# A change to a kernel

A Trainium2 kernel in raw Bass. Each change is traced through the code before it is run; then its result is given, and at the end why.

## The inputs

From the reference program:

~~~python
D_MODEL = 1024
BATCH = 1
SEQ = 512
DEPTH = 1
GRID_W = 64
CTX_LEN = 256
D_CONV = 512
CONV_W = 3
D_RWKV = 512
HEAD_SIZE = 64
N_RWKV_HEADS = D_RWKV // HEAD_SIZE
D_MIX = D_CONV + D_RWKV
D_DECAY_LORA = 64
D_AAA_LORA = 64
D_GATE_LORA = 128
COL_SIZES = (D_CONV, D_CONV, D_CONV, D_RWKV, D_RWKV, D_RWKV, D_GATE_LORA, D_DECAY_LORA, D_DECAY_LORA, D_AAA_LORA, D_AAA_LORA)
COL_SPLITS = (512, 1024, 1536, 2048, 2560, 3072, 3200, 3264, 3328, 3392)
D_IN_PROJ = 3 * D_CONV + 3 * D_RWKV + D_GATE_LORA + 2 * D_DECAY_LORA + 2 * D_AAA_LORA
N_KEYS = 128
N_EXPERTS = N_KEYS * N_KEYS
PEER_HEADS = 8
PEER_TOPK = 16
D_QUERY = 256
D_HALF = D_QUERY // 2
PEER_CHUNK = 128
NORM_EPS = 1e-6
LNX_EPS = 64e-5
kernel_name = 'hybrid_conv_rwkv7_peer_dit_layer'
_drawn_inputs = setup_inputs
def setup_inputs(seed: int = 0) -> dict:
    key = jax.random.key(seed)
    ks = jax.random.split(key, 25)
    L, D = DEPTH, D_MODEL
    def nrm(k, shape, s):
        return jax.random.normal(k, shape, jnp.float32) * s
    return {
        'x': nrm(ks[0], (BATCH, SEQ, D), 1.0),
        'c': nrm(ks[1], (BATCH, D), 1.0),
        'ctx': nrm(ks[2], (BATCH, CTX_LEN, D), 1.0),
        'c_ctx': nrm(ks[3], (D,), 1.0),
        'w_mod': nrm(ks[4], (L, D, 6 * D), 0.5 * D ** -0.5),
        'b_mod': nrm(ks[5], (L, 6 * D), 0.01),
        'norm_gains': 1.0 + nrm(ks[6], (L, 4, D), 0.05),
        'w_in': nrm(ks[7], (L, D, D_IN_PROJ), D ** -0.5),
        'w_out': nrm(ks[8], (L, D_MIX, D), D_MIX ** -0.5),
        'conv_w': nrm(ks[9], (L, CONV_W, D_CONV), CONV_W ** -0.5),
        'tshift_mu': jax.random.uniform(ks[10], (L, 2, 3, D_RWKV), jnp.float32, 0.0, 0.5),
        'decay_w0': jax.random.uniform(ks[11], (L, 2, D_RWKV), jnp.float32, -6.0, 0.0),
        'decay_w2': nrm(ks[12], (L, 2, D_DECAY_LORA, D_RWKV), 0.5 * D_DECAY_LORA ** -0.5),
        'iclr_a0': nrm(ks[13], (L, 2, D_RWKV), 0.5),
        'iclr_a2': nrm(ks[14], (L, 2, D_AAA_LORA, D_RWKV), 0.5 * D_AAA_LORA ** -0.5),
        'gate_w2': nrm(ks[15], (L, D_GATE_LORA, D_RWKV), D_GATE_LORA ** -0.5),
        'k_k': 0.85 + nrm(ks[16], (L, D_RWKV), 0.05),
        'k_a': 1.0 + nrm(ks[17], (L, D_RWKV), 0.05),
        'r_k': nrm(ks[18], (L, N_RWKV_HEADS, HEAD_SIZE), 0.1),
        'lnx_g': 1.0 + nrm(ks[19], (L, D_RWKV), 0.05),
        'lnx_b': nrm(ks[20], (L, D_RWKV), 0.01),
        'peer_wq': nrm(ks[21], (L, D, PEER_HEADS * D_QUERY), D ** -0.5),
        'peer_subkeys': nrm(ks[22], (L, PEER_HEADS, 2, N_KEYS, D_HALF), D_HALF ** -0.5),
        'peer_u': nrm(ks[23], (L, N_EXPERTS, D), D ** -0.5),
        'peer_v': nrm(ks[24], (L, N_EXPERTS, D), D ** -0.5),
    }
def setup_inputs(seed=0):
    import zlib
    import numpy as np
    out = dict(_drawn_inputs(seed))
    spreads = {}
    factors = {'lnx_b': 5.396}
    for name, (base, spread) in spreads.items():
        noise = np.random.default_rng([zlib.crc32(name.encode()), seed]).standard_normal(out[name].shape)
        drawn = base * np.exp(spread * noise) if base else spread * noise
        out[name] = __import__('jax').numpy.asarray(drawn.astype(out[name].dtype))
    for name, factor in factors.items():
        out[name] = (out[name] * factor).astype(out[name].dtype)
    return out
~~~

## The kernel

This version passes the check below. Parts that the changes do not touch are left out, as marked.

~~~python
import concourse.bass as bass
from concourse import mybir
from contextlib import ExitStack
F32 = mybir.dt.float32
U32 = mybir.dt.uint32
ALU = mybir.AluOpType
ACT = mybir.ActivationFunctionType
AX = mybir.AxisListType
P = 128
D = 1024
KT = D // P
T = 512
# ... lines 13 to 52 left out
def _layer(nc, stack, x, c, ctx_in, c_ctx, w_mod, b_mod, norm_gains, w_in, w_out, conv_w, tshift_mu,
# ... lines 54 to 60 left out
    class Cut:
        def __init__(self, at, end=ARENA):
            self.at, self.end = at, end
        def __call__(self, *shape):
# ... lines 65 to 72 left out
            elif len(shape) == 3:
                a = a.rearrange("p (a b c) -> p a b c", b=shape[1], c=shape[2])
            elif len(shape) == 4:
# ... lines 76 to 94 left out
    hT = cut(KT, TT)
    wring = cut(3, KT, P)
    s3 = cut.at
    ctxn = cut(NTC, D)
    wm = [cut(KT, w) for _, w in MOD_SLABS[:-1]]
# ... lines 100 to 104 left out
    cc = cut(2, KT)
    ccs = cut(2, KT)
    ssq = cut(8)
    rstd = cut(8)
    tab = cut(KT, 2)
# ... lines 110 to 112 left out
    silb = cut(KT, DT)
    sq = cut(D)
    wm.append(cut(KT, MOD_SLABS[-1][1]))
# ... lines 116 to 197 left out
    cut.at += 2 * D + KT * DT
# ... lines 199 to 210 left out
    h2T0 = cut(KT, P)
# ... lines 212 to 227 left out
    wq_early = arena[:, s3 + 8 * D:s3 + 24 * D].rearrange("p (h k n) -> p h k n", k=KT, n=2 * P)
# ... lines 229 to 351 left out
    mixer_output = sem("mixer_output")
# ... lines 353 to 391 left out
    wmod_v = w_mod[0].rearrange("(p k) n -> p k n", k=KT)
# ... lines 393 to 476 left out
    def out_products(t, bank, h, ks):
        for k in ks:
            a = (yconv if k < PAIRS else gate)[:, k % PAIRS, P * t:P * t + P]
            m = nc.tensor.matmul(psum[bank + h][:, :], a, wo[:, k, 512 * h:512 * h + 512], start=k == 0, stop=k == KT - 1)
        return m
# ... lines 482 to 706 left out
    def scalar4(act, conv_copy):
        def copies(mm, i, which):
# ... lines 709 to 718 left out
            elif (cb, i) == (2, 3):
# ... lines 720 to 816 left out
    def vector4(dve, conv_rows):
# ... lines 818 to 882 left out
        def do(m, nxt, chain):
# ... lines 884 to 915 left out
            elif 0 < p < PAIRS - 1 and b == 2:
# ... lines 917 to 933 left out
    def tensor4(pe, conv_product):
# ... lines 935 to 1066 left out
        def tail():
# ... lines 1068 to 1070 left out
            out_products(0, 0, 0, (0, 1))
            apply_chunk(NBLK - 1, 0)
            out_products(0, 0, 0, (2,))
            read_state(NBLK - 1, 1)
            out_products(0, 0, 0, (3,))
# ... lines 1076 to 1078 left out
            out_products(0, 0, 0, (4,))
            read_state(NBLK - 1, 2)
            out_products(0, 0, 0, (5,))
            apply_chunk(NBLK - 1, 2)
            out_products(0, 0, 0, (6,))
            read_state(NBLK - 1, 3)
            pe.wait_ge(y_moved, 2 * (PAIRS - 1))
            out_products(0, 0, 1, (0,))
# ... lines 1087 to 1116 left out
    def sync5(sp):
# ... lines 1118 to 1143 left out
        sp.wait_ge(mixer_output, NT)
# ... lines 1145 to 1179 left out
    def square_first_outputs(act):
        act.wait_ge(halves_made, 1)
        nc.scalar.activation(H2N0[:, 0:512], psum[0][:, :], ACT.Square, accum_out=stats5[:, 0:1]).then_inc(square_sums, 1)
        act.wait_ge(mixer_output, 1)
# ... lines 1184 to 1187 left out
    def square_outputs(act, t, bank):
        act.wait_ge(mixer_output, t + 1)
        src = psum_all[:, 512 * bank:512 * bank + D]
        if t:
            act.wait_ge(norm1_scalar, 4 * t)
            nc.scalar.activation(H2N[:, t, :], src, ACT.Identity)
        i = nc.scalar.activation(out_tile if t else H2N0, src, ACT.Square, accum_out=stats5[:, 4 * t:4 * t + 1])
        i.then_inc(norm1_scalar, 1)
        act.wait_ge(norm1_scalar, 4 * t + 1)
        if t:
            credit(act, mixer_moved, 1)
        nc.scalar.activation(stats5[:, 4 * t + 1:4 * t + 2], stats5[:, 4 * t:4 * t + 1], ACT.Sqrt, bias=eps[:, 0:1],
                             scale=1.0 / D).then_inc(norm1_scalar, 1)
# ... lines 1201 to 1327 left out
        sum_squares(dve, 4)
        scale_heads(dve, 4)
    def turn_rows(pe, t):
        for h in range(2):
            if t == 0:
                pe.wait_ge(h2_rows, 2 + h + 1)
            for k in range(4):
                m = nc.tensor.transpose(psum[h][:, P * k:P * k + P], norm_row(t)[:, P * (4 * h + k):P * (4 * h + k) + P], ident)
            m.then_inc(h2_transposed, 1)
    def project_out(t, bank):
        out_products(t, bank, 0, range(KT))
        out_products(t, bank, 1, range(KT)).then_inc(mixer_output, 1)
    def tensor5(pe):
        def subkeys(b):
            if b == 2:
                pe.wait_ge(subkeys_moved, 1)
            elif b == 3:
                pe.wait_ge(y_moved, 2 * PAIRS)
            for i in range(4):
                m = nc.tensor.transpose(psum[SUBKEY_BANKS[b]][:, P * i:P * i + P], skn[:, 4 * b + i], ident)
            m.then_inc(subkeys_transposed, 1)
        def queries(h):
            if h >= 2:
                pe.wait_ge(scores_moved, h - 1)
            if h == 0:
                pe.wait_ge(wq_first, 16)
            elif h == 1:
                pe.wait_ge(wq_low, 48)
            elif h == 4:
                pe.wait_ge(wq_high, 64)
            for a in range(2):
                for k in range(KT):
                    if (h, a) == (0, 0) and k in (0, 4):
                        pe.wait_ge(h2_columns, k // 4 + 1)
                    m = nc.tensor.matmul(QUERY_BANKS[h % 2][:, P * a:P * a + P], wq_early[:, h, k, P * a:P * a + P], h2T0[:, k],
                                         start=k == 0, stop=k == KT - 1)
            m.then_inc(queries_done, 1)
        def scores(h):
            pe.wait_ge(subkeys_moved, h // 2 + 1)
            pe.wait_ge(queries_moved, h + 1)
            for a in range(2):
                m = nc.tensor.matmul(QUERY_BANKS[h % 2][:, P * (2 + a):P * (3 + a)], qT[:, h % 2, P * a:P * a + P], skT[:, 2 * h + a],
                                     start=True, stop=True)
            m.then_inc(scores_done, 1)
        out_products(0, 0, 1, (1, 2, 3, 4, 5))
        pe.wait_ge(head_norm_vector, head_step(3, 6))
        pe.wait_ge(state_read_split, LAST)
        pe.wait_ge(y_from_state, 8 * PAIRS)
        nc.tensor.transpose(psum[4][:, 0:P], two_chunks(PAIRS - 1, 0), ident).then_inc(y_transposed, 1)
        out_products(0, 0, 1, (6,))
        pe.wait_ge(y_gated, 2 * PAIRS)
        out_products(0, 0, 0, (7,)).then_inc(halves_made, 1)
        out_products(0, 0, 1, (7,)).then_inc(mixer_output, 1)
        pe.wait_ge(cond_loaded, 48)
        pe.wait_ge(y_from_chunk, 8 * PAIRS)
        pe.wait_ge(y_moved, 2 * PAIRS - 1)
        for b in range(3):
            subkeys(b)
        for d in range(2):
            pe.wait_ge(back_scalar[d], NBS * NBLK)
        out_products(1, 6, 0, range(3))
        turn_rows(pe, 0)
        queries(0)
        scores(0)
        queries(1)
        for h in range(2, HEADS):
            queries(h)
            scores(h - 1)
            if h == 3:
                pe.wait_ge(head_norm_vector, head_step(4, 6))
                for t in range(1, NT):
                    m = nc.tensor.transpose(psum[1][:, P * (t - 1):P * t], two_chunks(PAIRS - 1, t), ident)
                m.then_inc(y_transposed, 1)
            elif h == 6:
                subkeys(3)
        scores(HEADS - 1)
        out_products(1, 6, 0, range(3, PAIRS))
        out_products(1, 6, 1, range(PAIRS))
        pe.wait_ge(y_gated, 2 * PAIRS + 2)
        out_products(1, 6, 0, range(PAIRS, KT))
# ... lines 1408 to 1414 stand in the diff
    V_LAG = 4
    LAST_HEAD = NT * HEADS - 1
    LAST_ROWS = [j for k in range(RING) for j in (RING + k, k)]
    MULTIPLIED = LAST_ROWS[1::2]
    SUMMED = [j for j in LAST_ROWS if j not in MULTIPLIED]
    PRODUCTS = NSL * LAST_HEAD + len(MULTIPLIED)
    tail_sum, tail_squares = arena[:, h2T_at:h2T_at + D], arena[:, h2T_at + D:h2T_at + 2 * D]
    def last_row(j):
        if j < RING:
            return v_ring[:, j], v_rows[j], 32 * LAST_HEAD + 16
        return u_ring[:, j - RING], u_rows[j - RING], 32 * LAST_HEAD + 48
    out_v = out[0].rearrange("(t p) d -> t p d", p=P)
    def tiles6(engine, body, tail):
        for t in range(NT):
            body(t, t == 0)
        tail()
    def late_head(t, h):
        if not isinstance(t, int) or t > 1:
            return None
        n = h - 5 if t == 0 else h + 3
        return n if 0 <= n < HEADS else None
    def sync6(sp):
        for t in range(NT - 1):
            sp.wait_ge(final_vector, 4 * t + 8)
            sp.dma_start(out_v[t], out_tile).then_inc(output_stored, 16)
        for h in range(2):
            sp.wait_ge(final_vector, 4 * (NT - 1) + 7 + 2 * h)
            sp.dma_start(out_v[NT - 1][:, 512 * h:512 * h + 512], out_tile[:, 512 * h:512 * h + 512]).then_inc(output_stored, 16)
        sp.wait_ge(output_stored, 16 * NT + 32)
    def pool6(pool):
        def gather(kind, g, hi, j, first):
            ring, table, sems, used = [(u_ring, peer_u[0], u_rows, dots), (v_ring, peer_v[0], v_rows, experts_added)][kind]
            if not (first and hi == 0 and j < RING):
                pool.wait_ge(used, NSL * g + j + 1 - RING)
            pool.indirect_dma_start(ring[:, j % RING, :], None, table,
                                    bass.IndirectOffsetOnAxis(ap=idx[:, hi % 4, j:j + 1].bitcast(U32), axis=0)
                                    ).then_inc(sems[j % RING], 16)
        def body(t, first):
            for h in range(HEADS):
                g = t * HEADS + h
                if first and h == 0:
                    pool.wait_ge(first_experts, 1)
                else:
                    pool.wait_ge(experts_chosen, g + 1)
                for j in range(NSL):
                    if first and (h, j) == (0, NSL // 2):
                        pool.wait_ge(experts_chosen, 1)
                    if first and h == 0 and j < RING and j % 2 == 0:
                        pool.wait_ge(queries_done, j // 2 + 1)
                    gather(0, g, h, j, first)
                    if first and h == 0:
                        if j >= 10 and j % 2 == 0:
                            pool.wait_ge(queries_done, j // 2)
                        if j >= 10:
                            gather(1, 0, 0, j - 10, True)
                        if j == NSL - 1:
                            pool.wait_ge(queries_done, HEADS)
                            gather(1, 0, 0, 6, True)
                            gather(1, 0, 0, 7, True)
                    elif first and h == 1:
                        if j >= RING + V_LAG:
                            gather(1, 0, 0, j - V_LAG, True)
                    elif j >= V_LAG:
                        gather(1, g - 1, (h - 1) % HEADS, j - V_LAG, False)
                    else:
                        gather(1, g - 2, (h - 2) % HEADS, NSL - V_LAG + j, False)
        def tail():
            for j in range(NSL - V_LAG, NSL):
                gather(1, LAST_HEAD - 1, HEADS - 2, j, False)
            for j in LAST_ROWS:
                if j < RING:
                    gather(1, LAST_HEAD, HEADS - 1, j, False)
                    continue
                pool.wait_ge(dots, NSL * LAST_HEAD + j + 1)
                row, landed, _ = last_row(j)
                pool.indirect_dma_start(row, None, peer_v[0],
                                        bass.IndirectOffsetOnAxis(ap=idx[:, (HEADS - 1) % 4, j:j + 1].bitcast(U32), axis=0)
                                        ).then_inc(landed, 16)
        tiles6(pool, body, tail)
    def scalar6(act):
        def diags(g, hp, js):
            for j in js:
                if not (isinstance(g, int) and g == 0 and j < 4):
                    act.wait_ge(experts_added, NSL * g + j - 3)
                nc.scalar.activation(diag[:, j % 4], ident, ACT.Identity, scale=expert_w[:, hp % 2, j:j + 1]).then_inc(weight_diagonals, 1)
        def diag_pairs(g, hp, js):
            for j in js:
                if j % 2 == 0:
                    act.wait_ge(experts_added, NSL * g + j - 2)
                i = nc.scalar.activation(diag[:, j % 4], ident, ACT.Identity, scale=expert_w[:, hp % 2, j:j + 1])
                if j % 2:
                    i.then_inc(weight_diagonals, 2)
        def last_diagonals():
            act.wait_ge(expert_weights, LAST_HEAD + 1)
            for k, j in enumerate(MULTIPLIED):
                act.wait_ge(experts_added, NSL * LAST_HEAD + k - 3)
                nc.scalar.activation(diag[:, k % 4], ident, ACT.Identity,
                                     scale=expert_w[:, LAST_HEAD % 2, j:j + 1]).then_inc(weight_diagonals, 1)
        def finish_last():
            t = NT - 1
            nc.scalar.activation(final_stats[:, 5:6], eps[:, 0:1], ACT.Sqrt)
            act.wait_ge(experts_added, PRODUCTS + 1)
            nc.scalar.activation(tail_squares, psum_all[:, 6 * 512:8 * 512], ACT.Square, accum_out=final_stats[:, 0:1]).then_inc(final_scalar, 1)
            act.wait_ge(final_scalar, 4 * t + 1)
            nc.scalar.activation(final_stats[:, 3:4], final_stats[:, 0:1], ACT.Sqrt, bias=eps[:, 0:1], scale=1.0 / D).then_inc(final_scalar, 1)
        def exps(g):
            act.wait_ge(experts_chosen, g + 1)
            act.wait_ge(probabilities, 2 * g)
            nc.scalar.activation(prob, top[:, g % 2], ACT.Exp, bias=neg_largest[:, g % 2:g % 2 + 1],
                                 accum_out=exp_sum[:, 0:1]).then_inc(probabilities_raised, 1)
        def take_outputs(t):
            act.wait_ge(experts_added, NSL * HEADS * (t + 1))
            act.wait_ge(output_stored, 16 * t + 16)
            nc.scalar.activation(out_tile, psum_all[:, 6 * 512:8 * 512], ACT.Identity).then_inc(final_scalar, 1)
            act.wait_ge(final_scalar, 4 * t + 1)
            act.wait_ge(final_vector, 4 * t + 4)
            for h in range(2):
                i = nc.scalar.activation(square_dump[:, 0:512], out_tile[:, 512 * h:512 * h + 512], ACT.Square,
                                         accum_out=final_stats[:, h:h + 1])
                i.then_inc(final_scalar, 1)
                if h == 0:
                    act.wait_ge(final_scalar, 4 * t + 2)
        def root_of_squares(t):
            act.wait_ge(final_vector, 4 * t + 5)
            nc.scalar.activation(final_stats[:, 3:4], final_stats[:, 2:3], ACT.Sqrt, bias=eps[:, 0:1], scale=1.0 / D).then_inc(final_scalar, 1)
        def late_query(i):
            act.wait_ge(late_queries, i + 1)
            nc.scalar.activation(qB[:, i % 2], LATE_QUERY_BANKS[i % 2][:, 0:3 * P], ACT.Identity).then_inc(late_queries_moved, 1)
        def late_scores(i):
            act.wait_ge(late_scores_done, i + 1)
            nc.scalar.activation(SC[:, 1:NT, i, :], v3(LATE_SCORE_BANKS[i % 2][:, 0:3 * P]), ACT.Identity).then_inc(late_scores_moved, 1)
        def body(t, first):
            for h in range(HEADS):
                g = t * HEADS + h
# ... lines 1549 to 1558 stand in the diff
                    square_rows(act, 2)
                    diags(1, 1, range(4, 8))
                    square_outputs(act, 3, 0)
                    diags(1, 1, range(8, 12))
                elif first and h == 3:
                    move_columns(act, 1)
                    move_columns(act, 2)
                    act.wait_ge(expert_weights, 3)
                    diags(2, 2, range(4))
                    square_rows(act, 3)
                    diags(2, 2, range(4, 12))
                elif late is not None:
                    act.wait_ge(expert_weights, g)
                    diags(g - 1, (h - 1) % HEADS, range(4))
                    late_query(2 * late)
                    diags(g - 1, (h - 1) % HEADS, range(4, 9))
                    late_scores(2 * late)
                    late_query(2 * late + 1)
                    diags(g - 1, (h - 1) % HEADS, range(9, 12))
                    if h == 1 and not first:
                        root_of_squares(t - 1)
                elif h or not first:
                    act.wait_ge(expert_weights, g)
                    diag_pairs(g - 1, (h - 1) % HEADS, range(8))
                    diag_pairs(g - 1, (h - 1) % HEADS, range(8, 12))
                    if h == 1 and not first:
                        root_of_squares(t - 1)
                if g + 1 < NT * HEADS:
                    exps(g + 1)
                nc.scalar.activation(final_stats[:, 6:7], eps[:, 0:1], ACT.Gelu)
                act.wait_ge(dots, NSL * (g + 1))
                if h == HEADS - 1 and t + 1 < NT:
                    nc.scalar.activation(h2cur, H2N[:, t + 1, :], ACT.Identity).then_inc(h2_current, 1)
                nc.scalar.activation(gelu_dot[:, h % 2], acts[:, h % 2], ACT.Gelu).then_inc(gelus, 1)
                if g and late is None and not (first and h < 4):
                    diag_pairs(g - 1, (h - 1) % HEADS, range(12, NSL))
                elif g and late is None:
                    diags(g - 1, (h - 1) % HEADS, range(12, NSL))
                    if first and h == 3:
                        move_columns(act, 3)
                elif g:
                    diags(g - 1, (h - 1) % HEADS, range(12, 14))
                    late_scores(2 * late + 1)
                    diags(g - 1, (h - 1) % HEADS, range(14, NSL))
                if h == 0 and first:
                    act.wait_ge(rows_finished, 9)
                    square_outputs(act, 1, 6)
                elif h == 0:
                    take_outputs(t - 1)
        def tail():
            last_diagonals()
            finish_last()
        tiles6(act, body, tail)
    def vector6(dve):
        NL = LINKS
        u16, p16 = i16.bitcast(U32), pos.bitcast(U32)
        def linked(g, n):
            dve.wait_ge(topk_links, NL * g + n)
        def key_scores(g, s):
            t, h = g // HEADS, g % HEADS
            return SC[:, t, 2 * h + s] if t else SC0[:, 2 * h + s]
        def best_keys(g):
            if g < HEADS:
                dve.wait_ge(scores_moved, g + 1)
            else:
                dve.wait_ge(late_scores_moved, 2 * (g % HEADS) + 2)
            for s in range(2):
                i = nc.vector.max(v16[s][:, 0:8], key_scores(g, s))
            i.then_inc(topk_links, 1)
        def keys_left(g):
            linked(g, 1)
            for s in range(2):
                nc.vector.max_index(u16[:, s, 0:8], v16[s][:, 0:8], key_scores(g, s))
                i = nc.vector.match_replace(scores_left[:, s], v16[s][:, 0:8], key_scores(g, s), -3.0e38)
            i.then_inc(topk_links, 1)
        def next_keys(g):
            linked(g, 2)
            for s in range(2):
                i = nc.vector.max(v16[s][:, 8:16], scores_left[:, s])
            i.then_inc(topk_links, 1)
# ... lines 1639 to 1724 left out
            step(nc.vector.max_index(p16[:, 0:8], top[:, 0, 0:8], cand[:, 0:FIRST_CAND]))
            numbers(0, FIRST_CAND).then_inc(first_experts, 1)
            nc.vector.tensor_scalar(neg_largest[:, 0:1], top[:, 0, 0:1], -1.0, None, ALU.mult)
            for s in range(2):
                i = nc.vector.match_replace(scores_left[:, s], v16[s][:, 0:8], key_scores(0, s), -3.0e38)
            step(i)
            for s in range(2):
                i = nc.vector.max(v16[s][:, 8:16], scores_left[:, s])
            step(i)
            places_of(1)
            pairs_of(ROWS)
            step(nc.vector.match_replace(cand_left[:, 0:NCAND], top[:, 0, 0:8], cand[:, 0:NCAND], -3.0e38))
            step(nc.vector.max(top[:, 0, 8:16], cand_left[:, 0:NCAND]))
            step(nc.vector.max_index(p16[:, 8:16], top[:, 0, 8:16], cand_left[:, 0:NCAND]))
            numbers(1, NCAND).then_inc(experts_chosen, 1)
            credit(dve, topk_links, NL - 1)
        TOPK_STEPS = (best_keys, keys_left, next_keys, next_places, key_numbers, candidates, best_pairs, pairs_left, next_pairs,
                      next_pair_places, places, place_found, number_found, number_summed, experts_out)
        EARLY_STEPS = ((0,), (1,), (2,), (3, 4), (5,), (6, 7), (8, 9), (10, 11), (12, 13, 14))
        def topk_beside(g, j):
            if g < 2 and j < len(EARLY_STEPS):
                for k in EARLY_STEPS[j]:
                    TOPK_STEPS[k](g + 1)
            if g >= 2 and j < 7 and g + 1 < NT * HEADS:
                TOPK_STEPS[j + 8](g + 1)
            if g >= 1 and j >= 8 and g + 2 < NT * HEADS:
                TOPK_STEPS[j - 8](g + 2)
        def sum_inverted(g):
            dve.wait_ge(probabilities_raised, g + 1)
            nc.vector.reciprocal(exp_sum[:, 1:2], exp_sum[:, 0:1]).then_inc(probabilities, 1)
        def softmax(g, hp):
            dve.wait_ge(probabilities, 2 * g + 1)
            nc.vector.tensor_scalar(softmax_w[:, hp % 2], prob, exp_sum[:, 1:2], None, ALU.mult).then_inc(probabilities, 1)
        def sum_squares(t):
            dve.wait_ge(final_scalar, 4 * t + 3)
            nc.vector.tensor_tensor(final_stats[:, 2:3], final_stats[:, 0:1], final_stats[:, 1:2], ALU.add).then_inc(final_vector, 1)
        def invert_root(t):
            dve.wait_ge(final_scalar, 4 * t + 4)
            nc.vector.reciprocal(final_stats[:, 4:5], final_stats[:, 3:4]).then_inc(final_vector, 1)
        def scale_outputs(t):
            dve.wait_ge(final_vector, 4 * t + 6)
            nc.vector.scalar_tensor_tensor(out_tile, out_tile, final_stats[:, 4:5], g2row, ALU.mult, ALU.mult).then_inc(final_vector, 1)
        def add_rows(t):
            dve.wait_ge(final_vector, 4 * t + 7)
            nc.vector.tensor_tensor(out_tile, out_tile, xn[:, t, :], ALU.add).then_inc(final_vector, 1)
        def weigh(g):
            dve.wait_ge(gelus, g + 1)
            if g >= 2:
                dve.wait_ge(weight_diagonals, NSL * (g - 1))
            nc.vector.tensor_tensor(expert_w[:, g % 2], gelu_dot[:, g % 2], softmax_w[:, g % 2], ALU.mult).then_inc(expert_weights, 1)
        credit(dve, final_vector, 4)
        credit(dve, output_stored, 16)
        dve.wait_ge(rows_finished, 7)
        topk_in_halves()
        dve.wait_ge(rows_finished, 9)
        def body(t, first):
            for h in range(HEADS):
                g = t * HEADS + h
                if first and h == 0:
                    dve.wait_ge(h2_current, 1)
                if h >= 3 or not first:
                    dve.wait_ge(experts_added, NSL * (g - 2))
                for j in range(NSL):
                    if j == 1 and g:
                        weigh(g - 1)
                    if h == 1 and not first and j == 13:
                        sum_squares(t - 1)
                    if h == 2 and not first and j in (5, 6, 7):
                        {5: invert_root, 6: scale_outputs, 7: add_rows}[j](t - 1)
                    topk_beside(g, j)
                    if j == (2 if g else 6):
                        sum_inverted(g)
                    if j == (3 if g else 7):
                        softmax(g, h)
                    if h == 0 and not first and j == FROM_SBUF:
                        dve.wait_ge(h2_current, t + 1)
                    h2_row = H2N[:, t, :] if h == 0 and not first and j < FROM_SBUF else h2cur
                    dve.wait_ge(u_rows[j % RING], 32 * g + 16 * (j // RING) + 16)
                    nc.vector.tensor_tensor_reduce(u_ring[:, j % RING, :], u_ring[:, j % RING, :], h2_row, 1.0, 0.0, ALU.mult, ALU.add,
                                                   acts[:, h % 2, j:j + 1]).then_inc(dots, 1)
# ... lines 1805 to 1813 stand in the diff
            dve.wait_ge(expert_weights, LAST_HEAD + 1)
            for k, j in enumerate(SUMMED):
                row, landed, n = last_row(j)
                weight = expert_w[:, LAST_HEAD % 2, j:j + 1]
                dve.wait_ge(landed, n)
                if k:
                    dve.wait_ge(tail_rows_summed, k)
                    i = nc.vector.scalar_tensor_tensor(tail_sum, row, weight, tail_sum, ALU.mult, ALU.add)
                else:
                    i = nc.vector.tensor_scalar(tail_sum, row, weight, None, ALU.mult)
                i.then_inc(tail_rows_summed, 1)
        def finish_last():
            t = NT - 1
            dve.wait_ge(final_scalar, 4 * t + 2)
            nc.vector.reciprocal(final_stats[:, 4:5], final_stats[:, 3:4]).then_inc(final_vector, 1)
            dve.wait_ge(output_stored, 16 * t + 16)
            dve.wait_ge(final_vector, 4 * t + 5)
            for h in range(2):
                cols = slice(512 * h, 512 * h + 512)
                nc.vector.scalar_tensor_tensor(out_tile[:, cols], PO[h][:, :], final_stats[:, 4:5],
                                               g2row[:, cols], ALU.mult, ALU.mult).then_inc(final_vector, 1)
                dve.wait_ge(final_vector, 4 * t + 6 + 2 * h)
                nc.vector.tensor_tensor(out_tile[:, cols], out_tile[:, cols], xn[:, t, cols], ALU.add).then_inc(final_vector, 1)
        def tail():
            sum_rows()
            finish_last()
        tiles6(dve, body, tail)
    def tensor6(pe):
        def experts(g, hp, js):
            for j in js:
                pe.wait_ge(weight_diagonals, NSL * g + j + 1)
                pe.wait_ge(v_rows[j % RING], 32 * g + 16 * (j // RING) + 16)
                for h in range(2):
                    m = nc.tensor.matmul(PO[h][:, :], diag[:, j % 4], v_ring[:, j % RING, 512 * h:512 * h + 512],
                                         start=hp == 0 and j == 0, stop=hp == HEADS - 1 and j == NSL - 1)
                m.then_inc(experts_added, 1)
        def expert_pairs(g, hp):
            for j in range(NSL):
                if j % 2 == 0:
                    pe.wait_ge(weight_diagonals, NSL * g + j + 2)
                pe.wait_ge(v_rows[j % RING], 32 * g + 16 * (j // RING) + 16)
                for h in range(2):
                    m = nc.tensor.matmul(PO[h][:, :], diag[:, j % 4], v_ring[:, j % RING, 512 * h:512 * h + 512],
                                         start=hp == 0 and j == 0, stop=hp == HEADS - 1 and j == NSL - 1)
                if j % 2:
                    m.then_inc(experts_added, 2)
        def columns(t):
            pe.wait_ge(h2_rows, 2 * t + 4)
            if t == 1:
                pe.wait_ge(mixer_moved, 3)
            else:
                pe.wait_ge(h2_columns, 2 * t)
            turn_rows(pe, t)
        def late_query(i):
            pe.wait_ge(wq_loaded[i // 2 % 2], 16 * (i // 4) + 16)
            if i == 0:
                pe.wait_ge(h2_columns, 2 * NT)
            elif i % 2 == 0:
                pe.wait_ge(late_scores_moved, i)
            a = P * (i % 2)
            for k in range(KT):
                m = nc.tensor.matmul(LATE_QUERY_BANKS[i % 2][:, 0:3 * P], wq2[i // 2 % 2][:, k, a:a + P], h2T[:, k],
                                     start=k == 0, stop=k == KT - 1)
            m.then_inc(late_queries, 1)
        def late_scores(i):
            pe.wait_ge(late_queries_moved, i + 1)
            for t in range(3):
                m = nc.tensor.matmul(LATE_SCORE_BANKS[i % 2][:, P * t:P * t + P], qB[:, i % 2, P * t:P * t + P], skT[:, i],
                                     start=True, stop=True)
            m.then_inc(late_scores_done, 1)
        def body(t, first):
            for h in range(HEADS):
                g = t * HEADS + h
                late = late_head(t, h)
                if h == 1 and not first and late is None:
                    pe.wait_ge(final_scalar, 4 * t - 3)
                if first and h == 0:
# ... lines 1891 to 1897 stand in the diff
                    project_out(3, 0)
                    experts(1, 1, range(4, NSL))
                elif first and h == 3:
                    columns(1)
                    columns(2)
                    experts(2, 2, range(12))
                    columns(3)
                    experts(2, 2, range(12, NSL))
                elif late is not None:
                    late_query(2 * late)
                    if h == 1 and not first:
                        pe.wait_ge(final_scalar, 4 * t - 3)
                    experts(g - 1, (h - 1) % HEADS, range(5))
                    late_scores(2 * late)
                    late_query(2 * late + 1)
                    experts(g - 1, (h - 1) % HEADS, range(5, 13))
                    late_scores(2 * late + 1)
                    experts(g - 1, (h - 1) % HEADS, range(13, NSL))
                else:
                    expert_pairs(g - 1, (h - 1) % HEADS)
        def last_products():
            for k, j in enumerate(MULTIPLIED):
                row, landed, n = last_row(j)
                pe.wait_ge(weight_diagonals, NSL * LAST_HEAD + k + 1)
                pe.wait_ge(landed, n)
                for h in range(2):
                    m = nc.tensor.matmul(PO[h][:, :], diag[:, k % 4], row[:, 512 * h:512 * h + 512], start=False, stop=False)
                m.then_inc(experts_added, 1)
            pe.wait_ge(tail_rows_summed, len(SUMMED))
            for h in range(2):
                m = nc.tensor.matmul(PO[h][:, :], ident, tail_sum[:, 512 * h:512 * h + 512], start=False, stop=True)
            m.then_inc(experts_added, 1)
        tiles6(pe, body, last_products)
    n_masks = 4 + 4 * 2 + 16 + 4 + 4 + 5 + 5
    later_stages = {'sync': (sync5, sync6), 'pool': (pool4, pool5, pool6), 'scalar': (scalar5, scalar6),
                    'vector': (vector5, vector6), 'tensor': (tensor5, tensor6)}
    @block.sync
    def _(sp):
        sp.dma_start(cc[:, 0, :], c[0].rearrange("(p k) -> p k", k=KT)).then_inc(cond_loaded, 16)
        sp.dma_start(cc[:, 1, :], c_ctx.rearrange("(p k) -> p k", k=KT)).then_inc(cond_loaded, 16)
        def mod_slab(i):
            at, w = MOD_SLABS[i]
            sp.dma_start(wm[i], wmod_v[:, :, at:at + w]).then_inc(wmod_loaded[i], 16)
        mod_slab(0)
        mod_slab(1)
        for t in range(NTC):
            sp.dma_start(ctxn[:, t, :], ctx_v[t]).then_inc(context_loaded[t], 16)
        sp.dma_start(prow[0:16, :], b_mod[0, 0:2048].rearrange("(r q) -> r q", q=P)).then_inc(param_rows_loaded, 16)
        sp.dma_start(prow[16:24, :], norm_gains[0, 0].rearrange("(r q) -> r q", q=P)).then_inc(param_rows_loaded, 16)
        par_rows = [tshift_mu[0, 0, 0], tshift_mu[0, 0, 1], tshift_mu[0, 0, 2],
                    tshift_mu[0, 1, 0], tshift_mu[0, 1, 1], tshift_mu[0, 1, 2],
                    decay_w0[0, 0], decay_w0[0, 1], iclr_a0[0, 0], iclr_a0[0, 1],
                    k_k[0], k_a[0], r_k[0].rearrange("h n -> (h n)"), lnx_g[0], lnx_b[0],
                    conv_w[0, 0], conv_w[0, 1], conv_w[0, 2]]
        for n, row in enumerate(par_rows):
            sp.dma_start(prow2[4 * n:4 * n + 4, :], row.rearrange("(r q) -> r q", q=P)).then_inc(param_rows_loaded, 16)
        mod_slab(2)
        for t in range(2):
            sp.dma_start(xn[:, t, :], x_v[t]).then_inc(latents_loaded[t], 16)
        mod_slab(3)
        for t in range(2, NT):
            sp.dma_start(xn[:, t, :], x_v[t]).then_inc(latents_loaded[t], 16)
        mod_slab(4)
        for j, col in enumerate([25 * P, 26 * P, 24 * P]):
            sp.dma_start(wring[:, j], win_v[:, :, col:col + P]).then_inc(win_loaded[j], 16)
        sp.wait_ge(hT_latent, KT)
        sp.wait_ge(hT_context, KT)
        def lora_loads(p):
            for d in range(2):
                sp.dma_start(lora[DH * d:DH * d + DH, d, 0, :],
                             decay_w2[0, d, :, bass.ds(p * P, P)]).then_inc(lora_loaded, 16)
                sp.dma_start(lora[DH * d:DH * d + DH, d, 1, :],
                             iclr_a2[0, d, :, bass.ds(p * P, P)]).then_inc(lora_loaded, 16)
            sp.dma_start(gw, gate_w2[0, :, bass.ds(p * P, P)]).then_inc(lora_loaded, 16)
        def row_load(p, e, i):
            at = p * (2 * T) + (2 * D + T * e)
            sp.dma_start(row_weights[e][i], wmod_v[:, 4 * i:4 * i + 4, bass.ds(at, T)]).then_inc(row_weights_loaded[e], 16)
        def pair_loads(p, first, last):
            for j, base in enumerate((16, 12, 20)):
                if j == 2:
# ... lines 1978 to 2010 left out
    def _(pool):
# ... lines 2012 to 2029 left out
        pool.wait_ge(hT_latent, KT)
        pool.wait_ge(hT_context, KT)
# ... lines 2032 to 2056 left out
    def _(act):
# ... lines 2058 to 2087 left out
        for k in range(KT):
# ... lines 2089 to 2177 left out
    def _(dve):
# ... lines 2179 to 2211 left out
        for k in range(KT):
# ... lines 2213 to 2329 left out
    def _(pe):
# ... lines 2331 to 2392 left out
        def project(j, bx, bc, loads):
            pe.wait_ge(win_loaded[j], loads)
            for k in range(KT):
                m = nc.tensor.matmul(psum[bx][:, 0:T], wring[:, j, k, :], hT[:, k, TC:TT], start=k == 0, stop=k == KT - 1)
                if bc is not None:
                    m = nc.tensor.matmul(psum[bc][:, 0:TC], wring[:, j, k, :], hT[:, k, 0:TC], start=k == 0, stop=k == KT - 1)
            m.then_inc(projections_made, 1)
        pe.wait_ge(win_loaded[0], 16)
        for k in range(KT):
            pe.wait_ge(hT_latent, k + 1)
            nc.tensor.matmul(psum[0][:, 0:T], wring[:, 0, k, :], hT[:, k, TC:TT], start=k == 0, stop=k == KT - 1)
            pe.wait_ge(hT_context, k + 1)
            m = nc.tensor.matmul(psum[1][:, 0:TC], wring[:, 0, k, :], hT[:, k, 0:TC], start=k == 0, stop=k == KT - 1)
# ... lines 2406 to 2469 left out
        def conv_product(q, j, half=None):
            if half != 1:
                if j == 0:
                    pe.wait_ge(projections_evacuated, 3 * PAIRS + (3 if q < 2 else 3 + q))
                elif q >= 2 and j == 1:
                    pe.wait_ge(conv_steps, 4 * q + 5)
                elif q >= 2:
                    pe.wait_ge(stage3_vector_done, q + 2)
                pe.wait_ge(win_loaded[j], q * 16 + 16 * (PAIRS + 2))
            for k in range(KT) if half is None else range(4 * half, 4 * half + 4):
                m = nc.tensor.matmul(psum[CONV_BANKS[q][j]][:, 0:T], wring[:, j, k, :], hT[:, k, TC:TT], start=k == 0, stop=k == KT - 1)
# ... lines 2481 to 2518 left out
~~~

## The check

Each version is built for the chip and then run in the instruction-level simulator with its race detector on. The run must end, and the outputs must be finite and agree with the reference within bounds. A version can fail by a data race, a semaphore race, a deadlock, NaN or inf, wrong values, a read of memory that it has not written, or a refusal by the build. The simulator fills memory that was never written with NaN and refuses most reads of bytes that still belong to an earlier tile.

## Change 1, to the kernel above

~~~diff
--- before.py
+++ after.py
@@ -1408,7 +1408,7 @@
         out_products(1, 6, 1, range(PAIRS, KT)).then_inc(mixer_output, 1)
         pe.wait_ge(scores_moved, HEADS)
         pe.wait_ge(y_moved, 2 * PAIRS)
-        project_out(2, 0)
+        out_products(2, 0, 0, range(KT))
     PO = [psum[6], psum[7]]
     NSL = TOPK
     FROM_SBUF = 3
@@ -1549,10 +1549,10 @@
                 late = late_head(t, h)
                 if first and h == 1:
                     act.wait_ge(expert_weights, 1)
-                    diags(0, 0, range(4))
+                    diags(0, 0, range(8))
+                    square_outputs(act, 2, 0)
                     square_rows(act, 1)
-                    square_outputs(act, 2, 0)
-                    diags(0, 0, range(4, 12))
+                    diags(0, 0, range(8, 12))
                 elif first and h == 2:
                     act.wait_ge(expert_weights, 2)
                     diags(1, 1, range(4))
@@ -1805,9 +1805,9 @@
                     if first and (h, j) == (0, 5):
                         dve.wait_ge(y_moved, 2 * PAIRS)
                         gate_tiles(dve, PAIRS - 1, slice(P, T), 2 * PAIRS)
-                    if first and (h, j) in ((1, 3), (2, 1), (3, 1)):
+                    if first and (h, j) in ((1, 7), (2, 1), (3, 1)):
                         norm_outputs(dve, h)
-                    elif first and (h, j) in ((1, 8), (2, 6), (3, 6)):
+                    elif first and (h, j) in ((1, 13), (2, 6), (3, 6)):
                         norm_rows(dve, h)
         def sum_rows():
             weigh(LAST_HEAD)
@@ -1891,7 +1891,9 @@
                     continue
                 elif first and h == 1:
                     pe.wait_ge(mixer_moved, 1)
-                    experts(0, 0, range(NSL))
+                    experts(0, 0, range(4))
+                    out_products(2, 0, 1, range(KT)).then_inc(mixer_output, 1)
+                    experts(0, 0, range(4, NSL))
                 elif first and h == 2:
                     experts(1, 1, range(4))
                     pe.wait_ge(mixer_moved, 2)
~~~

### Trace

1. The hunks, in diff order.
 - tensor5 end: `project_out(2, 0)` becomes `out_products(2, 0, 0, range(KT))`. This keeps bank 0 and drops bank 1 and the `mixer_output` increment from here.
 - scalar6, h == 1: `diags(0, 0, range(8))`, then `square_outputs(act, 2, 0)`, then `square_rows(act, 1)`, then `diags` 8 to 11. The two square calls change places.
 - vector6: `norm_outputs(dve, 1)` moves from j = 3 to j = 7, and `norm_rows(dve, 1)` from j = 8 to j = 13.
 - tensor6, h == 1: four experts, then `out_products(2, 0, 1, range(KT))` into bank 1 with the `mixer_output` increment, then experts 4 to 15.

2. Tensor split, bank 1. Does anything else use psum[1] between the end of tensor5 and the new place? On the printed TensorE order, tensor6 at h == 0 ends in `continue`. At h == 1 it waits on `mixer_moved` 1 and runs experts 0 to 3 into `PO = [psum[6], psum[7]]`. The transposes of the last pair into psum[1] come earlier, at tensor5's h == 3, and `pe.wait_ge(y_moved, 2 * PAIRS)` still stands before the split. `columns(1)`, which writes psum[1] through `turn_rows`, comes at h == 3 of tensor6. Bank 1 is free for the products.

3. Operands of the moved half. The products read `gate` and `yconv` for tile 2 and `wo`. The `y_gated` wait of `2 * PAIRS + 2` comes before the first half and therefore before the second. Each bank's chain has `start=k == 0` and `stop=k == KT - 1`, and the two halves lie in separate banks; the experts between them write psum[6] and psum[7], so they clear no has_written bits of bank 0. The Trainium skill's PSUM page limits that clear to the bank being written. `wo` being overwritten before h == 1 rests on unseen lines.

4. Count of `mixer_output`. Tile 0 gives 1 and tile 1 gives 2. The moved half gives 3, and `project_out(3, 0)` gives 4. `square_outputs(act, 2, 0)` opens with `act.wait_ge(mixer_output, t + 1)`, which is 3. The increment sits on bank 1's last matmul, later in TensorE program order than bank 0's products, and the Trainium skill's TensorE page says that MATMULs complete in program order. The value 3 covers both banks.

5. Diagonals against experts. Does `diags(0, 0, range(8))` hang before the squares? For g = 0, j = 0 to 3 wait for nothing. For j = 4, 5, 6 and 7 the waits are `NSL * g + j - 3` = 1, 2, 3 and 4. `experts(0, 0, range(4))` takes `weight_diagonals` 1 to 4 and raises `experts_added` to 4. Then bank 1's products run without needing a diagonal. ScalarE passes j = 7 and reaches `square_outputs(act, 2, 0)` with `mixer_output` 3 coming. This part closes.

6. The new order of the squares. What must hold on `norm1_scalar` when `square_outputs(act, 2, 0)` runs? The lines are `if t: act.wait_ge(norm1_scalar, 4 * t)`, so 8 is needed. The function itself then adds one on the `Square`, waits for `4 * t + 1` = 9, and adds one on the `Sqrt`, reaching 10. So the numbering gives each tile four increments: two from `square_outputs`, and two more before the next tile's call.

7. Which instructions make the other two? For tile 1, `square_outputs(act, 1, 6)` runs at the end of h == 0. It waits for 4, goes to 5 and, with its root, to 6. It fills `stats5[:, 4]` and `stats5[:, 5]`, a stride of four per tile. The step left for tile 1 is `square_rows(act, 1)`, the square and root of the rows, whose body lies in the left-out lines. In the old order it ran directly before `square_outputs(act, 2, 0)`, and the same pattern stands at h == 2: `square_rows(act, 2)` and then `square_outputs(act, 3, 0)`, which needs 12. After tile 2's squares reach 10, `square_rows(act, 2)` is the scalar work that brings it to 12.

8. Could some other source supply 7 and 8 before `square_rows(act, 1)`? The printed ScalarE calls between `square_outputs(act, 1, 6)` and the new call are exps, gelu work and `diags`. Those increment `probabilities_raised`, `gelus` and `weight_diagonals`. `credit(act, mixer_moved, 1)` names another semaphore. A surplus left from tile 0 would let tile 1's `wait_ge(norm1_scalar, 5)` pass before its own `Square` had finished, so it would not guard the read of the sum. The exact count is 4 at tile 1's start and 6 at its end. A VectorE increment of a semaphore with this name is not printed; VectorE has its own norm steps.

9. Running the new order with numbers: ScalarE at g = 1 issues eight diagonals and meets `wait_ge(mixer_output, 3)`, which TensorE meets. Then it meets `wait_ge(norm1_scalar, 8)` with the value at 6. `square_rows(act, 1)`, which would take it to 8, is behind this wait on the same queue. The Trainium skill's PSUM page calls the ScalarE queue strict FIFO, so nothing passes the wait. ScalarE stops there.

10. Do the VectorE hunks release it? `norm_outputs(dve, 1)` at (1, 7) serves tile 1 from its root; its result is what `square_rows(act, 1)` squares. Running it later or earlier adds nothing visible to `norm1_scalar`. `norm_rows(dve, 1)` at (1, 13) needs the row root of tile 1, which ScalarE never makes, so VectorE stops too.

11. The rest follows: TensorE runs experts 4 to 7 on the eight diagonals and stops at `weight_diagonals` 9. GpSimd stops on `experts_added`. Nothing remains to move any of them.

12. Weighing: the bank split, the diagonals and the `mixer_output` count close. The swapped squares leave `square_outputs(act, 2, 0)` waiting for a count whose last two increments come from the next call on its own queue. That is met on every schedule and before any value could go wrong. The unseen body of `square_rows` is the one doubt, but the four-per-tile numbering needs its two increments. The forecast is a deadlock.

Verdict before the run: it deadlocks (chance of passing: 7 in 100).

### Result

The version deadlocked.

~~~text
DeadlockException: Deadlock detected!
simulate(): machine quiescent with 11 timeline(s) still parked — deadlock:
  Core 0: ACT waits for an instruction of its own.
  The program has branches, so an instruction said to be still to come may never run.
  Core 0: ACT is stuck at I-7080 (Activation, kernel.py:1193): norm1_scalar (Sem202) is 6 and must be >= 8. ACT I-7081 (Activation, kernel.py:1194) would add 1, but comes 1 instruction after this wait, on the same engine; 9 more instructions would add to it.
  Core 0: PE is stuck at I-16768 (EventSemaphore, just before kernel.py:1847): weight_diagonals (Sem248) is 8 and must be >= 9. ACT I-7090 (Activation, kernel.py:1499) would add 1, but comes 6 instructions after I-7080, where ACT is stuck; 335 more instructions would add to it.
  Core 0: DVE is stuck at I-10116 (Reciprocal, kernel.py:1252): norm1_scalar (Sem202) is 6 and must be >= 8. ACT I-7081 (Activation, kernel.py:1194) would add 1, but comes 1 instruction after I-7080, where ACT is stuck; 9 more instructions would add to it.
  Core 0: PL is stuck at I-1993 (RegisterMove, just before kernel.py:1449): experts_added (Sem249) is 8 and must be >= 9. PE I
~~~

## Trying a fix

Steps 6 to 9 found this fault: at h == 1, `square_outputs(act, 2, 0)` stands before `square_rows(act, 1)`. The message's ACT stop, `norm1_scalar` 6 against 8, is that wait; the PE, DVE and PL stops follow from it. The repair must put the row squares first; `square_rows(act, 2)` already has that order.

~~~diff
--- before.py
+++ after.py
@@ -1551,6 +1551,6 @@
                     act.wait_ge(expert_weights, 1)
                     diags(0, 0, range(8))
+                    square_rows(act, 1)
                     square_outputs(act, 2, 0)
-                    square_rows(act, 1)
                     diags(0, 0, range(8, 12))
                 elif first and h == 2:
~~~

ScalarE reaches the row squares after eight diagonals, and `norm_outputs(dve, 1)` at (1, 7) depends on nothing behind them, so the count should reach 8 before `square_outputs(act, 2, 0)` asks for it. `norm_rows(dve, 1)` at (1, 13) then has its root. The split of tile 2 over banks 0 and 1 stays. The risk is something in left-out lines that reuses bank 1 or the operands earlier than the moved products; `project_out(3, 0)` using `wo` later makes that unlikely. Chance of passing: 90 in 100.

The patched version passed the check.

The pass confirms that `square_rows(act, 1)` supplies what the wait lacked; the patched version was not run on a chip. The patch cures the fault and gives up only the exchange of the two square calls. The bank split, the eight early diagonals and the moved norm calls stay, none of them tested alone. The forecast that `norm_outputs(dve, 1)` "depends on nothing behind them" guessed at its left-out body; the run found no deadlock there.

## Why change 1 failed

The rule is that an engine cannot pass a wait when the count still missing can come only from its own later instructions. It comes from the message and from the Trainium skill's PSUM page, which calls ScalarE's queue strict FIFO. Before the change, `square_rows(act, 1)` stood directly before `square_outputs(act, 2, 0)` and protected its wait. A chip would hang too, since the wait is part of the program.

The trace in hindsight. Steps 6 to 9 decided it. Step 8 is false in part: "between `square_outputs(act, 1, 6)` and the new call are exps, gelu work and `diags`". `exps(1)` and the gelu of g = 0 come before `square_outputs(act, 1, 6)`; between the calls stand only `act.wait_ge(expert_weights, 1)` and `diags(0, 0, range(8))`, which raises `weight_diagonals`. The conclusion is unaffected. The two runs settle the doubt of steps 7 and 12 over the unseen `square_rows`: with it behind the wait the count stayed at 6, and with it in front the patched version passed. The message also bears out step 11: `experts_added` is 8 and PE waits for `weight_diagonals` 9. Step 3 left the life of `wo` to unseen lines; the patched version keeps that split and passes in the simulator.

To carry over. When calls on one engine that share a counted semaphore are reordered, recompute the value each call waits for and check that the increments it needs come from earlier instructions of that engine or from another engine that can still reach them.
